# A change to a kernel

A Trainium2 kernel in raw Bass. Each change is traced through the code before it is run; then its result is given, and at the end why.

## The inputs

From the reference program:

~~~python
D_MODEL = 1024
BATCH = 1
SEQ = 256
DEPTH = 1
CHUNK = 64
D_MIX = D_MODEL
D_SSM = D_MIX // 2
SSM_GROUP = 16
N_SSM_GROUPS = D_SSM // SSM_GROUP
SSM_STATE = 64
D_ATT = D_MIX - D_SSM
HEAD_DIM = 64
N_HEADS = D_ATT // HEAD_DIM
Q_BLOCK = 128
N_EXPERTS = 64
TOP_K = 8
N_EXPERT_GROUPS = 8
TOPK_GROUPS = 4
D_EXPERT = 256
D_SHARED = 256
ROUTED_SCALE = 2.5
TOKEN_BLOCK = 128
EPS = 1e-6
DT_MIN = 1e-3
DT_MAX = 1e-1
LAMBDA_RE_MAX = -1e-4
kernel_name = "hymba_s5_stickbreak_moe_block"
_drawn_inputs = setup_inputs
def setup_inputs(seed: int = 0) -> dict:
    key = jax.random.key(seed)
    ks = jax.random.split(key, 32)
    f32 = jnp.float32
    L, G, P, H = DEPTH, N_SSM_GROUPS, SSM_STATE, SSM_GROUP
    nrm = lambda k, shape, s: jax.random.normal(k, shape, f32) * s
    gain = lambda k, shape: 1.0 + 0.01 * jax.random.normal(k, shape, f32)
    d_in = D_SSM + 3 * D_ATT
    return {
        "x": jax.random.normal(ks[0], (BATCH, SEQ, D_MODEL), f32),
        "g_mix": gain(ks[1], (L, D_MODEL)),
        "w_in": nrm(ks[2], (L, D_MODEL, d_in), D_MODEL ** -0.5),
        "lam_re": -0.5 + 0.01 * jax.random.normal(ks[3], (L, G, P), f32),
        "lam_im": jnp.pi * jnp.arange(P, dtype=f32)[None, None, :]
                  + 0.01 * jax.random.normal(ks[4], (L, G, P), f32),
        "b_re": nrm(ks[5], (L, G, P, H), (2.0 * H) ** -0.5),
        "b_im": nrm(ks[6], (L, G, P, H), (2.0 * H) ** -0.5),
        "c_re": nrm(ks[7], (L, G, H, P), (2.0 * P) ** -0.5),
        "c_im": nrm(ks[8], (L, G, H, P), (2.0 * P) ** -0.5),
        "d_skip": jax.random.normal(ks[9], (L, D_SSM), f32),
        "log_step": jax.random.uniform(ks[10], (L, G), f32, math.log(DT_MIN), math.log(DT_MAX)),
        "w_glu": nrm(ks[11], (L, D_SSM, D_SSM), D_SSM ** -0.5),
        "b_glu": nrm(ks[12], (L, D_SSM), 0.01),
        "g_q": gain(ks[13], (L, HEAD_DIM)),
        "g_k": gain(ks[14], (L, HEAD_DIM)),
        "g_out_ssm": gain(ks[15], (L, D_SSM)),
        "g_out_att": gain(ks[16], (L, D_ATT)),
        "w_out": nrm(ks[17], (L, D_MIX, D_MODEL), D_MIX ** -0.5),
        "g_ffn": gain(ks[18], (L, D_MODEL)),
        "w_router": nrm(ks[19], (L, D_MODEL, N_EXPERTS), D_MODEL ** -0.5),
        "router_bias": nrm(ks[20], (L, N_EXPERTS), 0.01),
        "e_w1": nrm(ks[21], (L, N_EXPERTS, D_MODEL, D_EXPERT), D_MODEL ** -0.5),
        "e_w3": nrm(ks[22], (L, N_EXPERTS, D_MODEL, D_EXPERT), D_MODEL ** -0.5),
        "e_w2": nrm(ks[23], (L, N_EXPERTS, D_EXPERT, D_MODEL), D_EXPERT ** -0.5),
        "s_w1": nrm(ks[24], (L, D_MODEL, D_SHARED), D_MODEL ** -0.5),
        "s_w3": nrm(ks[25], (L, D_MODEL, D_SHARED), D_MODEL ** -0.5),
        "s_w2": nrm(ks[26], (L, D_SHARED, D_MODEL), D_SHARED ** -0.5),
    }
def setup_inputs(seed=0):
    import zlib
    import numpy as np
    out = dict(_drawn_inputs(seed))
    spreads = {}
    factors = {}
    for name, (base, spread) in spreads.items():
        noise = np.random.default_rng([zlib.crc32(name.encode()), seed]).standard_normal(out[name].shape)
        drawn = base * np.exp(spread * noise) if base else spread * noise
        out[name] = __import__('jax').numpy.asarray(drawn.astype(out[name].dtype))
    for name, factor in factors.items():
        out[name] = (out[name] * factor).astype(out[name].dtype)
    return out
~~~

## The kernel

This version passes the check below. Parts that the changes do not touch are left out, as marked.

~~~python
from contextlib import ExitStack
import numpy as np
import concourse.bass as bass
from concourse import mybir
FP32 = mybir.dt.float32
BF16 = mybir.dt.bfloat16
I32 = mybir.dt.int32
ALU = mybir.AluOpType
ACT = mybir.ActivationFunctionType
AX = mybir.AxisListType
D = 1024
T = 256
DS = 512
KT = D // 128
G, P, H = 32, 64, 16
PR = G // 2
L = 8
C = T // L
NH, DH = 8, 64
# ... lines 20 to 28 stand in the diff
TWO_PI = 2 * np.pi
PI_DOWN = 3.1415925
ROUND_MAGIC = 12582912.0
RSQRT_MAGIC = 1597463007.0
def two_pi_parts():
    parts, rest = [], TWO_PI
    for bits in (10, 10, 24):
        scale = 2.0 ** (bits - 1 - np.floor(np.log2(abs(rest))))
        part = float(np.round(rest * scale) / scale)
        parts.append(float(np.float32(part)))
        rest -= parts[-1]
    return parts
def build(nc, I, out):
    ctx = ExitStack()
    with ctx:
        def sb(name, words, dt=FP32, parts=128):
            return ctx.enter_context(nc.sbuf_tensor(name, [parts, words], dt))
# ... lines 46 to 49 left out
        wreg = sb("wreg", 16384)
        acc = sb("acc", 2048)
        reg_a = sb("reg_a", 2048)
        reg_b = sb("reg_b", 2048)
        reg_c = sb("reg_c", 3072)
        reg_d = sb("reg_d", 2304)
        ident = sb("ident", 128)
        small = sb("small", 600)
        ps = [ctx.enter_context(nc.psum_tensor(f"bank{i}", [128, 512], FP32)) for i in range(8)]
        taken = {}
        def piece(region, words, size):
            at = taken.get(words, 0)
            taken[words] = at + size
            assert at + size <= region.shape[1], (words, at + size)
            return region[:, at:at + size]
# ... lines 65 to 99 left out
        hnC = reg_d[:, 0:2048].rearrange("p (k t) -> p k t", k=KT)
# ... lines 101 to 108 left out
        parts = [reg_c[:, 1024 * i:1024 * i + 1024].bitcast(BF16).rearrange("p (a k m) -> p a k m", a=2, k=KT)
# ... lines 110 to 112 left out
        sigt = reg_c[:, 0:1024].rearrange("p (m t) -> p m t", m=4)
        attE = [reg_d[:, 1152 * i:1152 * i + 384] for i in range(2)]
        attL = [reg_d[:, 1152 * i + 384:1152 * i + 768] for i in range(2)]
# ... lines 116 to 124 stand in the diff
        w_in = wreg[:, :].rearrange("p (n k c) -> p n k c", n=4, k=KT)
        w_out = wreg[:, 0:8192].rearrange("p (k n) -> p k n", k=KT)
# ... lines 127 to 134 stand in the diff
        rt = lambda n: piece(rt_region, "rt", n)
        rt_region = wreg[:, 8192:10240]
        w_rt = rt(KT * E).rearrange("p (k e) -> p k e", k=KT)
        two = lambda w: w.rearrange("p (a e) -> p a e", a=2)
        scores, biased, sel, repl, mask, gate_r = (two(rt(2 * E)) for _ in range(6))
# ... lines 140 to 145 left out
        mask_b = rt(E).bitcast(BF16).rearrange("p (a e) -> p a e", a=2)
        tri_b = rt(64).bitcast(BF16)
        ones_b = rt(64).bitcast(BF16)
        bias_bc = rt(E)
        lower = rt(64).rearrange("p (i j) -> p i j", i=NG)
        sm = lambda n: piece(small, "small", n)
        g_mix, g_ffn = sm(KT), sm(KT)
        gq, gk = sm(1), sm(1)
        g_os, g_oa, b_glu = sm(4), sm(4), sm(4)
        ones_col = sm(1)
        ssx, nm, ny, nt, nh = sm(2), sm(32), sm(32), sm(32), sm(32)
        ssqk = sm(32)
# ... lines 158 to 170 stand in the diff
        ident_ready negtri_ready iota_ready trib_ready onesb_ready lower_ready
        ones_ready ssx_ready xs_ready xT_even xT_odd xt_done spread_ready par_t_done par_evac ct_evac
        step_ready a_ready th_ready exps_ready u_done u_evac U_ready qk_done qk_evac qk_normed
        v_done v_evac gq_ready qkT_done qkT_act qkT_dve
        Et_ready Bbar_ready G_ready E_done E_act E_dve K_done K_evac diag_ready T_zero T_dma V_done S_ready
# ... lines 176 to 185 stand in the diff
        def chunked(ap):
            return ap.rearrange("p (c q a) -> p a q c", q=4, a=2)
        block = ctx.enter_context(nc.Block())
        @block.sync
        def _(sp):
# ... lines 191 to 216 left out
            sp.dma_start(g_ffn, I["g_ffn"].rearrange("o (p k) -> (o p) k", k=KT)).then_inc(S["gains_in"], 16)
# ... lines 218 to 226 left out
            for w, n in enumerate(("s_w1", "s_w3")):
                sp.dma_start(sh13[:, w], I[n].rearrange("o (p k) f -> (o p) k f", k=KT)).then_inc(S["sh_in"], 16)
            sp.dma_start(sh2, I["s_w2"].rearrange("o (p j) n -> (o p) j n", j=2)).then_inc(S["sh_in"], 16)
# ... lines 230 to 268 stand in the diff
            sp.wait_ge(S["out_done"], 64)
        @block.gpsimd
        def _(pool):
            n = [0]
            def step(ins):
                n[0] += 1
                ins.then_inc(S["pool_chain"], 1)
                pool.wait_ge(S["pool_chain"], n[0])
            step(nc.gpsimd.memset(ident[:, :], 0.0))
            nc.gpsimd.affine_select(out=ident[:, :], in_=ident[:, :], compare_op=ALU.not_equal, fill=1.0,
                                    base=0, pattern=[[-1, 128]], channel_multiplier=1).then_inc(S["ident_ready"], 1)
            nc.gpsimd.memset(Tm, 0.0).then_inc(S["T_zero"], 1)
# ... lines 281 to 287 stand in the diff
                nc.gpsimd.affine_select(out=d, in_=d, compare_op=ALU.is_gt, fill=0.0, base=0,
                                        pattern=[[0, 2], [1, 128]], channel_multiplier=-1).then_inc(S[done], 1)
# ... lines 290 to 297 left out
            step(nc.gpsimd.memset(tri_b, 1.0))
            nc.gpsimd.affine_select(out=tri_b, in_=tri_b, compare_op=ALU.is_gt, fill=0.0, base=0,
                                    pattern=[[1, 128]], channel_multiplier=-1).then_inc(S["trib_ready"], 1)
            nc.gpsimd.memset(ones_b, 1.0).then_inc(S["onesb_ready"], 1)
# ... lines 302 to 307 stand in the diff
        @block.tensor
        def _(pe):
            def mm(out_, lhsT, rhs, start=True, stop=True, **kw):
                return nc.tensor.matmul(out_, lhsT, rhs, start=start, stop=stop, **kw)
# ... lines 312 to 314 left out
            for k in range(KT):
                for a in range(2):
                    last = nc.tensor.transpose(ps[k][:, 128 * a:128 * a + 128], xsv[:, a, k, :], ident[:, :])
# ... lines 318 to 321 left out
            for n, t in enumerate((prm, prm2, prm3)):
                nc.tensor.transpose(ps[7][:, 16 * n:16 * n + 16], t[0:PR, :], ident[0:PR, 0:PR])
            nc.tensor.transpose(ps[7][0:16, 64:96], dS[0:G, :], ident[0:G, 0:G]).then_inc(S["par_t_done"], 1)
# ... lines 325 to 394 left out
            def add_logs(h):
# ... lines 396 to 399 left out
                mm(z[:, 256:384], negtri[:, :], Lm[:, 256:384], False, True, skip_group_check=True).then_inc(S["zi_done"], 1)
# ... lines 401 to 469 left out
            for a in range(2):
                for hf in range(2):
# ... lines 472 to 477 left out
                    last.then_inc(S["ops_done"], 1)
# ... lines 479 to 486 left out
            for a in range(2):
                for k in range(KT):
                    last = mm(ps[7][:, E * a:E * a + E], hn2T[:, k, 128 * a:128 * a + 128], w_rt[:, k, :], k == 0, k == KT - 1)
            last.then_inc(S["lg_done"], 1)
            pe.wait_ge(S["sh_in"], 48)
            for a in range(2):
                for k in range(KT):
                    last = mm(ps[a][:, :], hn2T[:, k, 128 * a:128 * a + 128], sh13[:, :, k, :], k == 0, k == KT - 1)
                last.then_inc(S["sh_up"], 1)
            pe.wait_ge(S["mask_ready"], 1)
            pe.wait_ge(S["trib_ready"], 1)
            pe.wait_ge(S["onesb_ready"], 1)
# ... lines 499 to 598 stand in the diff
                return nc.scalar.activation(out_, in_, ACT.Copy, scale=scale)
            act.wait_ge(S["x_in"], 64)
# ... lines 601 to 603 left out
            for k in range(1, KT, 2):
                act.wait_ge(S["xt_done"], k + 1)
                copy(hnC[:, k, :], ps[k][:, 0:256], scale=g_mix[:, k:k + 1])
                copy(chunked(hnT[:, k, :]), ps[k][:, 0:256].rearrange("p (a q c) -> p a q c", a=2, q=4),
                     scale=g_mix[:, k:k + 1]).then_inc(S["xT_odd"], 1)
            for i in range(2):
                act.wait_ge(S["par_t_done"], 2 + i)
                for half in range(2):
                    src = ps[5 + i][64 * half:64 * half + 64, :].rearrange("p (r i h) -> p r i h", r=PR, i=2)[:, :, half, :]
                    copy(Ct[i][64 * half:64 * half + 64, :, :], src).then_inc(S["ct_evac"], 1)
            uvv = uev.rearrange("p (g a h) -> p a g h", g=G, a=2)
            for a in range(2):
                act.wait_ge(S["u_done"], a + 1)
                copy(uvv[:, a], ps[a][:, :].rearrange("p (g h) -> p g h", g=G)).then_inc(S["u_evac"], 1)
# ... lines 618 to 624 left out
            nc.scalar.activation(cosv, th, ACT.Sin, scale=0.5).then_inc(S["exps_ready"], 1)
            for n in (0, 1):
                for a in range(2):
# ... lines 628 to 630 left out
                    copy(qk[:, a, 512 * n:512 * n + 512], bank[:, :]).then_inc(S["qk_evac"], 1)
            for n in range(0, 8, 2):
                act.wait_ge(S["E_done"], n + 1)
                copy(Em[:, 512 * n:512 * n + 512], ps[0][:, :]).then_inc(S["E_act"], 1)
# ... lines 635 to 639 left out
            for a in range(2):
                act.wait_ge(S["v_done"], a + 1)
                copy(v[:, a, :], ps[6 + a][:, :]).then_inc(S["v_evac"], 1)
            act.wait_ge(S["gq_ready"], 1)
            for n in (0, 1):
                act.wait_ge(S["qkT_done"], n + 1)
                copy(qT[:, 2 * n:2 * n + 2, :], ps[2 + n][:, :].rearrange("p (m t) -> p m t", m=2), scale=gq).then_inc(S["qkT_act"], 1)
# ... lines 647 to 656 left out
            def evac_pv(m):
# ... lines 658 to 660 left out
                copy(mixT[:, 4 + m, :].rearrange("p (a q c) -> p a q c", a=2, q=4), src, scale=g_oa[:, m:m + 1]).then_inc(S["pv_act"], 1)
# ... lines 662 to 673 left out
            copy(mixT[:, 0:2, :], ps[0][:, :].rearrange("p (m t) -> p m t", m=2)).then_inc(S["yT_act"], 1)
# ... lines 675 to 682 left out
            for k in range(1, KT, 2):
                act.wait_ge(S["hT_done"], k + 1)
                copy(hn2T[:, k, :], ps[k][:, 0:256], scale=g_ffn[:, k:k + 1]).then_inc(S["hT_act"], 1)
            act.wait_ge(S["lg_done"], 1)
            nc.scalar.activation(scores, ps[7][:, 0:2 * E].rearrange("p (a e) -> p a e", a=2), ACT.Sigmoid).then_inc(S["scores_ready"], 1)
            copy(parts[0], hs).then_inc(S["p1_ready"], 1)
            act.wait_ge(S["rest_ready"], 1)
            copy(parts[1], rest).then_inc(S["p2_ready"], 1)
            for a in range(2):
                act.wait_ge(S["sh_up"], a + 1)
                nc.scalar.activation(silu_o[a], ps[a][:, 0:256], ACT.Silu).then_inc(S["sh_silu"], 1)
# ... lines 694 to 734 stand in the diff
            def step(ins):
                n[0] += 1
                ins.then_inc(S["dve_chain"], 1)
                dve.wait_ge(S["dve_chain"], n[0])
            def tt(out_, a, b, op):
                return nc.vector.tensor_tensor(out_, a, b, op)
            def ts(out_, a, s1, op0, s2=None, op1=ALU.bypass):
                return nc.vector.tensor_scalar(out_, a, s1, s2, op0, op1)
            def stt(out_, a, s1, b, op0, op1):
                return nc.vector.scalar_tensor_tensor(out=out_, in0=a, scalar=s1, in1=b, op0=op0, op1=op1)
            def rsqrt_of_mean(ss, w, count):
                m, y, t = nm[:, 0:w], ny[:, 0:w], nt[:, 0:w]
                step(ts(m, ss, 1.0 / count, ALU.mult, EPS, ALU.add))
                ts(nh[:, 0:w], m, -0.5, ALU.mult)
                step(ts(y.bitcast(I32), m.bitcast(I32), -0.5, ALU.mult, RSQRT_MAGIC, ALU.add))
                for _ in range(3):
                    step(tt(t, y, y, ALU.mult))
                    step(tt(t, t, nh[:, 0:w], ALU.mult))
                    step(stt(y, t, 1.5, y, ALU.add, ALU.mult))
                return y
            def cmul(outs, x, y, tmps, done=step):
# ... lines 756 to 758 left out
                tt(tc, x[0], y[1], ALU.mult)
                step(tt(td, x[1], y[0], ALU.mult))
# ... lines 761 to 768 stand in the diff
            for a in range(2):
                ts(xs[:, a, :], acc[:, D * a:D * a + D], y[:, a:a + 1], ALU.mult).then_inc(S["xs_ready"], 1)
# ... lines 771 to 774 left out
            for k in range(0, KT, 2):
                dve.wait_ge(S["xt_done"], k + 1)
                ts(hnC[:, k, :], ps[k][:, 0:256], g_mix[:, k:k + 1], ALU.mult)
                ts(chunked(hnT[:, k, :]), ps[k][:, 0:256].rearrange("p (a q c) -> p a q c", a=2, q=4),
                   g_mix[:, k:k + 1], ALU.mult).then_inc(S["xT_even"], 1)
            dve.wait_ge(S["par_t_done"], 1)
            ts(lr, ps[7][:, 0:16], -1e-4, ALU.min)
# ... lines 782 to 787 left out
            ts(rho, mag, float(L), ALU.mult).then_inc(S["a_ready"], 1)
# ... lines 789 to 793 left out
            ts(th, th, PI_DOWN, ALU.min, -PI_DOWN, ALU.max).then_inc(S["th_ready"], 1)
# ... lines 795 to 847 left out
            products(GmV, Ct, list(range(L + 1)), -1, 0).then_inc(S["G_ready"], 1)
# ... lines 849 to 859 left out
            ts(gq, gq, float(DH) ** -0.5, ALU.mult).then_inc(S["gq_ready"], 1)
# ... lines 861 to 881 left out
            tt(Kv[:, :, 0:H], Kv[:, :, 0:H], Kdiag, ALU.add).then_inc(S["diag_ready"], 1)
# ... lines 883 to 906 left out
            tt(s3[5][:, :, 1:C], s3[6][:, :, 0:w], s3[7][:, :, 0:w], ALU.add).then_inc(S["S_ready"], 1)
            for n_ in (2, 3):
                dve.wait_ge(S["qkT_done"], n_ + 1)
                ts(kT[:, 2 * n_ - 4:2 * n_ - 2, :], ps[2 + n_][:, :].rearrange("p (m t) -> p m t", m=2), gk, ALU.mult).then_inc(S["qkT_dve"], 1)
            def clamp(h):
# ... lines 912 to 914 left out
                ts(attE[h % 2], ps[2 + h % 4][:, 0:384], 80.0, ALU.min).then_inc(S["zc_ready"], 1)
# ... lines 916 to 931 left out
            def add_projection(a, hf, bank, col):
                part = acc[:, D * a + 512 * hf:D * a + 512 * hf + 512]
                return stt(part, bank[:, :], rso[:, col + a:col + a + 1], part, ALU.mult, ALU.add)
            for a in range(2):
                for hf in range(2):
                    dve.wait_ge(S["opa_done"], 2 * a + hf + 1)
# ... lines 938 to 948 left out
            for m in range(4):
                ts(mixT[:, m, :], mixT[:, m, :], g_os[:, m:m + 1], ALU.mult).then_inc(S["ys_ready"], 1)
# ... lines 951 to 955 left out
            for a in range(2):
                for hf in range(2):
                    dve.wait_ge(S["ops_done"], 2 * a + hf + 1)
# ... lines 959 to 963 left out
            for a in range(2):
                ts(hs[:, a], acc[:, D * a:D * a + D].rearrange("p (m k) -> p k m", k=KT), y[:, a:a + 1], ALU.mult).then_inc(S["hs_ready"], 1)
            for k in range(0, KT, 2):
                dve.wait_ge(S["hT_done"], k + 1)
                ts(hn2T[:, k, :], ps[k][:, 0:256], g_ffn[:, k:k + 1], ALU.mult).then_inc(S["hT_dve"], 1)
            dve.wait_ge(S["scores_ready"], 1)
# ... lines 970 to 982 left out
            step(tt(gt_c, gt_c, eq_c, ALU.add))
            step(nc.vector.tensor_reduce(rk1, gt_c, AX.X, ALU.add))
            step(ts(gmask, rk1, float(TOPG), ALU.is_lt))
            step(ts(rk1, gmask, -1.0, ALU.add, BIG, ALU.mult))
# ... lines 987 to 989 left out
            step(tt(s4, s4, rk1.unsqueeze(3).to_broadcast([128, 2, NG, GE]), ALU.add))
# ... lines 991 to 993 left out
            step(tt(mask, repl, sel, ALU.not_equal))
            nc.vector.tensor_copy(mask_b, mask).then_inc(S["mask_ready"], 1)
            step(tt(gate_r, scores, mask, ALU.mult))
            step(nc.vector.tensor_reduce(gsum, gate_r, AX.X, ALU.add))
# ... lines 998 to 1076 stand in the diff
def kernel(**inputs):
    import numpy as _np
    import concourse.bacc as _bacc
# ... lines 1080 to 1087 left out
    out = nc.dram_tensor("out_h", (1, T, D), FP32, kind="ExternalOutput").ap()
# ... lines 1089 to 1091 left out
~~~

## The check

Each version is built for the chip and then run in the instruction-level simulator with its race detector on. The run must end, and the outputs must be finite and agree with the reference within bounds. A version can fail by a data race, a semaphore race, a deadlock, NaN or inf, wrong values, a read of memory that it has not written, or a refusal by the build. The simulator fills memory that was never written with NaN and refuses most reads of bytes that still belong to an earlier tile. The race detector takes semaphore waits and drains, with what follows from them, as order. Queue order serves between TensorE's matmuls and transposes, except in the row-tile case below; on another engine it does not order a compute instruction's write after an earlier compute instruction's read, whatever the distance. It also counts as data races, when nothing orders them, two engines on one PSUM bank and 32-partition quadrant, reads included; two matmuls from different row tiles of one tiling mode into one bank and quadrant; and two Pool instructions in which different Q7 cores both read or both write the same 16 partitions, the cores being counted from each operand's start partition. A wait on an engine's compute instruction covers its earlier compute instructions. Most reads of SBUF or PSUM bytes last written under another tensor's name are refused, padding included.

## Change 1, to the kernel above

~~~diff
--- before.py
+++ after.py
@@ -20,9 +20,13 @@
 E, TOPK, NG, GE, TOPG = 64, 8, 8, 8, 4
 F = 256
 SLOTS = 64
-EB = 8
+EB = 4
 NB = E // EB
 NPAIR = EB // 2
+MAX_EXTRA = 32
+assert MAX_EXTRA % EB == 0 and MAX_EXTRA >= T * TOPK // (SLOTS + 1)
+COLS = E + MAX_EXTRA + EB
+MAX_ITER = NB + MAX_EXTRA // EB
 EPS = 1e-6
 ROUTED_SCALE = 2.5
 BIG = 3.0e38
@@ -116,9 +120,9 @@
         attW = [reg_d[:, 1152 * i + 768:1152 * i + 1152] for i in range(2)]
         sqtmp = reg_d[:, 0:2048]
         rest = reg_d[:, 0:2048].rearrange("p (a k m) -> p a k m", a=2, k=KT)
-        Pm = reg_d[:, 0:512].bitcast(BF16).rearrange("p (a e s) -> p a e s", a=2, e=EB)
-        PG = reg_d[:, 512:1536].rearrange("p (a e s) -> p a e s", a=2, e=EB)
-        GmT = reg_a[:, 0:1024].rearrange("p (n a t) -> p n a t", n=NPAIR, a=2)
+        Pm = reg_d[:, 0:256].bitcast(BF16).rearrange("p (a e s) -> p a e s", a=2, e=EB)
+        PG = reg_d[:, 256:768].rearrange("p (a e s) -> p a e s", a=2, e=EB)
+        GmT = reg_a[:, 0:512].rearrange("p (n a t) -> p n a t", n=NPAIR, a=2)
         silu_o = [reg_b[:, 256 * i:256 * i + 256] for i in range(2)]
         act_o = [reg_b[:, 512 + 256 * i:768 + 256 * i] for i in range(2)]
         actT = [reg_b[:, 1024 + 256 * i:1280 + 256 * i].rearrange("p (j s) -> p j s", j=2) for i in range(2)]
@@ -127,8 +131,8 @@
         w_glu = wreg[:, 8192:10240].rearrange("p (k n) -> p k n", k=4)
         sh13 = wreg[:, 10240:14336].rearrange("p (w k f) -> p w k f", w=2, k=KT)
         sh2 = wreg[:, 14336:16384].rearrange("p (j n) -> p j n", j=2)
-        xTg = wreg[:, 0:4096].rearrange("p (k s) -> p k s", k=KT)
-        ysb = wreg[:, 4096:8192].rearrange("p (n d) -> p n d", n=NPAIR)
+        xTg = wreg[:, 0:2048].rearrange("p (k s) -> p k s", k=KT)
+        ysb = wreg[:, 2048:4096].rearrange("p (n d) -> p n d", n=NPAIR)
         ringV = ring[:, :].rearrange("p (s w) -> p s w", s=4)
         slot13 = [ringV[:, s, 0:4096].rearrange("p (w k f) -> p w k f", w=2, k=KT) for s in range(4)]
         slot2 = [ringV[:, s, 4096:6144].rearrange("p (j n) -> p j n", j=2) for s in range(4)]
@@ -158,13 +162,18 @@
         sso = sm(4)
         rso = sm(4)
         iota = sm(SLOTS)
-        PADE = E + EB
-        pos = sm(2 * PADE).rearrange("p (a e) -> p a e", a=2)
-        gate = sm(2 * PADE).rearrange("p (a e) -> p a e", a=2)
-        passes = small[:, taken["small"]:taken["small"] + 1].bitcast(I32)
-        taken["small"] += 1
-        mx = sm(2)
+        gate = sm(2 * COLS).rearrange("p (a e) -> p a e", a=2)
+        pos = reg_d[:, 2048:2048 + 2 * COLS].rearrange("p (a e) -> p a e", a=2)
+        n_iter = sm(1).bitcast(I32)
         gsum = sm(2)
+        rx_region = wreg[:, 4096:8192]
+        rx = lambda n: piece(rx_region, "rx", n)
+        pgT = rx(4 * 128)[0:E].rearrange("p (w a t) -> p w a t", w=2, a=2)
+        cnt, more, first, extra_its = rx(1), rx(1), rx(1), rx(1)
+        more_b = rx(1).bitcast(BF16)[:, 0:1]
+        depth, selx, offs = rx(MAX_EXTRA), rx(MAX_EXTRA), rx(MAX_EXTRA)
+        iota_x, e_col, ones_f = rx(MAX_EXTRA), rx(1), rx(128)
+        experts = rx(MAX_EXTRA).bitcast(I32)
         pos_b, gate_b = sm(2 * EB), sm(2 * EB)
         pos_b, gate_b = (w.rearrange("p (a e) -> p a e", a=2) for w in (pos_b, gate_b))
         names = """x_in gm_in params_in gains_in b_in c_in wu_in wq_in wk_in wv_in wo_in glu_in sh_in wr_in bias_in
@@ -176,10 +185,10 @@
         z_done zc_ready e_ready ln_ready sp_ready L_ready zi_done w_ready wm_ready pv_done pv_act
         y5_done y5_gelu ytok_ready yT_done yT_act yT_dve zg_done sig_ready sqs_ready ys_ready sso_done sso_evac
         opa_done ops_done h_ready ssh_ready hs_ready hT_done hT_act hT_dve p1_ready rest_ready p2_ready
-        parts_ready lg_done scores_ready mask_ready pos_done route_ready pbuilt
-        slots_chain pos_moved dve_chain pool_chain sh_up sh_silu sh_act sh_T sh_actT shd_done shared_added sh_done
+        parts_ready lg_done scores_ready mask_ready pos_done slots_ready pgT_done pgT_evac selx_ready
+        extra_done route_ready P_ready PG_ready slots_copied rx_ready cnt_done first_done dve_chain pool_chain sh_up sh_silu sh_act sh_T sh_actT shd_done acc_added
         gath_done xa xd gt_done gm_act gm_dve up_done silu_done act_ready t_done actT_ready down_done ya yd
-        comb_mm comb_done out_done""".split()
+        comb_mm out_done""".split()
         S = {n: sem(n) for n in names}
         w13_in = [sem(f"w13_in{s}") for s in range(4)]
         w2_in = [sem(f"w2_in{s}") for s in range(4)]
@@ -230,39 +239,34 @@
             w1v = I["e_w1"].rearrange("o e (p k) f -> (o e) p (k f)", k=KT)
             w3v = I["e_w3"].rearrange("o e (p k) f -> (o e) p (k f)", k=KT)
             w2v = I["e_w2"].rearrange("o e (p j) n -> (o e) p (j n)", j=2)
-            def load_pair(b, p, n=None):
-                if n is not None:
-                    sp.wait_ge(S["up_done"], n - 1)
-                for i in range(2):
-                    s = 2 * (p % 2) + i
-                    e = b * EB + (2 * p + i)
-                    sp.dma_start(ringV[:, s, 0:2048], w1v[bass.ds(e, 1)].rearrange("o p w -> (o p) w")).then_inc(w13_in[s], 16)
-                    sp.dma_start(ringV[:, s, 2048:4096], w3v[bass.ds(e, 1)].rearrange("o p w -> (o p) w")).then_inc(w13_in[s], 16)
-                if n is not None:
-                    sp.wait_ge(S["down_done"], n - 1)
-                for i in range(2):
-                    s = 2 * (p % 2) + i
-                    e = b * EB + (2 * p + i)
-                    sp.dma_start(ringV[:, s, 4096:6144], w2v[bass.ds(e, 1)].rearrange("o p w -> (o p) w")).then_inc(w2_in[s], 16)
+            def load_batch(experts_of, b=None):
+                for p in range(NPAIR):
+                    if b is not None:
+                        sp.wait_ge(S["up_done"], (b - 1) * NPAIR + (p + 1))
+                    for s in (2 * p, 2 * p + 1):
+                        e = experts_of[s]
+                        sp.dma_start(ringV[:, s, 0:2048], w1v[bass.ds(e, 1)].rearrange("o p w -> (o p) w")).then_inc(w13_in[s], 16)
+                        sp.dma_start(ringV[:, s, 2048:4096], w3v[bass.ds(e, 1)].rearrange("o p w -> (o p) w")).then_inc(w13_in[s], 16)
+                for p in range(NPAIR):
+                    if b is not None:
+                        sp.wait_ge(S["down_done"], (b - 1) * NPAIR + (p + 1))
+                    for s in (2 * p, 2 * p + 1):
+                        e = experts_of[s]
+                        sp.dma_start(ringV[:, s, 4096:6144], w2v[bass.ds(e, 1)].rearrange("o p w -> (o p) w")).then_inc(w2_in[s], 16)
             sp.wait_ge(S["y5_done"], 2)
-            load_pair(0, 0)
-            load_pair(0, 1)
+            load_batch(list(range(EB)))
             sp.wait_ge(S["zg_done"], 4)
             sp.dma_start(w_rt, I["w_router"].rearrange("o (p k) e -> (o p) k e", k=KT)).then_inc(S["wr_in"], 16)
             sp.dma_start(bias_bc, I["router_bias"].to_broadcast([128, E])).then_inc(S["bias_in"], 16)
-            with sp.Fori(0, NB - 1) as b:
-                for p, nb in ((2, b), (3, b), (0, b + 1), (1, b + 1)):
-                    load_pair(nb, p, nb * NPAIR + p)
-            for p in (2, 3):
-                load_pair(NB - 1, p, (NB - 1) * NPAIR + p)
+            with sp.Fori(1, NB) as b:
+                load_batch([b * EB + s for s in range(EB)], b)
             sp.wait_ge(S["route_ready"], 1)
-            n_pass = sp.value_load(passes[0:1, :], min_val=1, max_val=4)
-            with sp.If(n_pass > 1):
-                with sp.Fori(1, n_pass) as r:
-                    with sp.Fori(0, NB) as b:
-                        for p in range(NPAIR):
-                            load_pair(b, p, (r * NB + b) * NPAIR + p)
-            sp.wait_ge(S["comb_done"], n_pass * (NB * 4) + 1)
+            n_it = sp.value_load(n_iter[0:1, :], min_val=NB, max_val=MAX_ITER)
+            with sp.If(n_it > NB):
+                with sp.Fori(NB, n_it) as b:
+                    load_batch([sp.value_load(experts[0:1, bass.ds(b * EB - (E - s), 1)], min_val=0, max_val=E - 1)
+                                for s in range(EB)], b)
+            sp.wait_ge(S["acc_added"], n_it * 4 + 4)
             ov = out.rearrange("o (c q a) d -> q c (o a d)", q=4, a=2)
             for q in range(4):
                 sp.dma_start(ov[q], acc[32 * q:32 * q + 32, :]).then_inc(S["out_done"], 16)
@@ -281,7 +285,7 @@
             step(nc.gpsimd.memset(negtri[:, :], -1.0))
             nc.gpsimd.affine_select(out=negtri[:, :], in_=negtri[:, :], compare_op=ALU.is_ge, fill=0.0,
                                     base=0, pattern=[[-1, 128]], channel_multiplier=1).then_inc(S["negtri_ready"], 1)
-            nc.gpsimd.iota(iota, pattern=[[1, SLOTS]], base=0, channel_multiplier=0,
+            nc.gpsimd.iota(iota, pattern=[[1, SLOTS]], base=1, channel_multiplier=0,
                            allow_small_or_imprecise_dtypes=True).then_inc(S["iota_ready"], 1)
             def causal(buf, done):
                 d = buf.rearrange("p (b t) -> p b t", b=3)[:, 0::2, :]
@@ -302,6 +306,12 @@
             step(nc.gpsimd.memset(lower, 1.0))
             nc.gpsimd.affine_select(out=lower, in_=lower, compare_op=ALU.is_gt, fill=0.0, base=0,
                                     pattern=[[1, NG], [-1, NG]], channel_multiplier=0).then_inc(S["lower_ready"], 1)
+            pool.wait_ge(S["ops_done"], 4)
+            nc.gpsimd.iota(iota_x, pattern=[[1, MAX_EXTRA]], base=0, channel_multiplier=0,
+                           allow_small_or_imprecise_dtypes=True)
+            nc.gpsimd.iota(e_col, pattern=[[0, 1]], base=0, channel_multiplier=1,
+                           allow_small_or_imprecise_dtypes=True)
+            nc.gpsimd.memset(ones_f, 1.0).then_inc(S["rx_ready"], 1)
             pool.wait_ge(S["p2_ready"], 1)
             pool.wait_ge(S["rest_ready"], 1)
             nc.gpsimd.tensor_tensor(parts[2], rest, parts[1], ALU.subtract).then_inc(S["parts_ready"], 1)
@@ -499,100 +509,122 @@
             mm(ps[6][:, 0:E], tri_b, mask_b[:, 0, :])
             mm(ps[6][:, E:2 * E], tri_b, mask_b[:, 1, :], True, False)
             mm(ps[6][:, E:2 * E], ones_b, mask_b[:, 0, :], False, True)
-            mm(ps[6][:, 2 * E:3 * E], ones_b, mask_b[:, 0, :], True, False)
-            mm(ps[6][:, 2 * E:3 * E], ones_b, mask_b[:, 1, :], False, True).then_inc(S["pos_done"], 1)
+            mm(ps[6][0:E, 2 * E:2 * E + 1], mask_b[:, 0, :], ones_b[:, 0:1], True, False)
+            mm(ps[6][0:E, 2 * E:2 * E + 1], mask_b[:, 1, :], ones_b[:, 0:1], False, True).then_inc(S["pos_done"], 1)
+            pe.wait_ge(S["cnt_done"], 1)
+            mm(ps[6][0:E, 2 * E + 1:2 * E + 2], tri_b[0:E, 0:E], more_b[0:E, :])
+            mm(ps[6][:, 2 * E + 2:2 * E + 3], ones_b[0:E, :], more_b[0:E, :]).then_inc(S["first_done"], 1)
+            pe.wait_ge(S["slots_ready"], 1)
+            for w, t in enumerate((pos, gate)):
+                for a in range(2):
+                    last = nc.tensor.transpose(ps[7][0:E, 256 * w + 128 * a:256 * w + 128 * a + 128], t[:, a, 0:E], ident[:, :])
+            last.then_inc(S["pgT_done"], 1)
             for a in range(2):
                 pe.wait_ge(S["sh_act"], a + 1)
                 av = act_o[a].rearrange("p (m j) -> p j m", j=2)
                 for j in range(2):
                     last = nc.tensor.transpose(ps[4 + a][:, 128 * j:128 * j + 128], av[:, j, :], ident[:, :])
                 last.then_inc(S["sh_T"], 1)
+            pe.wait_ge(S["selx_ready"], 1)
+            pe.wait_ge(S["pgT_evac"], 1)
+            pe.wait_ge(S["rx_ready"], 1)
+            X = MAX_EXTRA
+            for a in range(2):
+                mm(ps[6][:, X * a:X * a + X], pgT[:, 0, a, :], selx[0:E, :], True, False)
+                mm(ps[6][:, X * a:X * a + X], ones_f[0:E, :], offs[0:E, :], False, True)
+                mm(ps[6][:, X * (2 + a):X * (3 + a)], pgT[:, 1, a, :], selx[0:E, :])
+            mm(ps[6][0:1, 4 * X:5 * X], e_col[0:E, :], selx[0:E, :]).then_inc(S["extra_done"], 1)
             for a in range(2):
                 pe.wait_ge(S["sh_actT"], a + 1)
                 if a:
-                    pe.wait_ge(S["shared_added"], 2)
+                    pe.wait_ge(S["acc_added"], 2)
                 for hf in range(2):
                     for j in range(2):
                         last = mm(ps[2 + hf][:, :], actT[a][:, j, :], sh2[:, j, 512 * hf:512 * hf + 512], j == 0, j == 1)
                     last.then_inc(S["shd_done"], 1)
             pe.wait_ge(S["route_ready"], 1)
+            def gather_slices(n):
+                for k in (2 * n, 2 * n + 1):
+                    o = ps[6 + n % 2][:, 256 * (k % 2):256 * (k % 2) + 256]
+                    for a in range(2):
+                        for w in range(3):
+                            last = mm(o, parts[w][:, a, k, :], Pm[:, a], a + w == 0, a + w == 3)
+                last.then_inc(S["gath_done"], 1)
             def up(it, p):
                 for i in range(2):
-                    pe.wait_ge(w13_in[2 * (p % 2) + i], (it * 2 + (p // 2 + 1)) * 32)
+                    pe.wait_ge(w13_in[2 * p + i], it * 32 + 32)
                 for k in range(KT):
                     for i in range(2):
                         e = 2 * p + i
-                        last = mm(ps[p % 2][64 * i:64 * i + 64, :], xTg[:, k, SLOTS * e:SLOTS * e + SLOTS],
-                                  slot13[2 * (p % 2) + i][:, :, k, :], k == 0, k == KT - 1)
+                        last = mm(ps[p][64 * i:64 * i + 64, :], xTg[:, k, SLOTS * e:SLOTS * e + SLOTS],
+                                  slot13[e][:, :, k, :], k == 0, k == KT - 1)
                 last.then_inc(S["up_done"], 1)
             def turn(it, p):
-                n = it * NPAIR + p
-                pe.wait_ge(S["act_ready"], n + 1)
-                av = act_o[p % 2].rearrange("p (m j) -> p j m", j=2)
+                pe.wait_ge(S["act_ready"], it * NPAIR + (p + 1))
+                av = act_o[p].rearrange("p (m j) -> p j m", j=2)
                 for j in range(2):
-                    last = nc.tensor.transpose(ps[4 + p % 2][:, 128 * j:128 * j + 128], av[:, j, :], ident[:, :])
+                    last = nc.tensor.transpose(ps[4 + p][:, 128 * j:128 * j + 128], av[:, j, :], ident[:, :])
                 last.then_inc(S["t_done"], 1)
             def down(it, p):
-                n = it * NPAIR + p
-                pe.wait_ge(S["actT_ready"], n + 1)
+                pe.wait_ge(S["actT_ready"], it * NPAIR + (p + 1))
                 for i in range(2):
-                    pe.wait_ge(w2_in[2 * (p % 2) + i], (it * 2 + (p // 2 + 1)) * 16)
+                    pe.wait_ge(w2_in[2 * p + i], it * 16 + 16)
                 if p:
-                    pe.wait_ge(S["ya"], n)
-                    pe.wait_ge(S["yd"], n)
+                    pe.wait_ge(S["ya"], it * NPAIR + p)
+                    pe.wait_ge(S["yd"], it * NPAIR + p)
                 for hf in range(2):
                     for j in range(2):
                         for i in range(2):
-                            last = mm(ps[2 + hf][64 * i:64 * i + 64, :], actT[p % 2][:, j, 64 * i:64 * i + 64],
-                                      slot2[2 * (p % 2) + i][:, j, 512 * hf:512 * hf + 512], j == 0, j == 1)
+                            last = mm(ps[2 + hf][64 * i:64 * i + 64, :], actT[p][:, j, 64 * i:64 * i + 64],
+                                      slot2[2 * p + i][:, j, 512 * hf:512 * hf + 512], j == 0, j == 1)
                 last.then_inc(S["down_done"], 1)
-            def batch(r, b):
-                it = r * NB + b
-                pe.wait_ge(S["pbuilt"], r * (NB + 1) + b + 1)
-                pe.wait_ge(S["comb_done"], it * 4 + 1)
-                for k in range(KT):
-                    if k >= 2:
-                        pe.wait_ge(S["xa" if k % 2 == 0 else "xd"], it * 4 + k // 2)
-                    for a in range(2):
-                        for n in range(3):
-                            last = mm(ps[6 + k % 2][:, :], parts[n][:, a, k, :], Pm[:, a], a + n == 0, a + n == 3)
-                    last.then_inc(S["gath_done"], 1)
+            pe.wait_ge(S["P_ready"], 1)
+            gather_slices(0)
+            gather_slices(1)
+            pe.wait_ge(S["xa"], 1)
+            gather_slices(2)
+            pe.wait_ge(S["xd"], 1)
+            gather_slices(3)
+            n_it = pe.value_load(n_iter[0:1, :], min_val=NB, max_val=MAX_ITER)
+            with pe.Fori(0, n_it) as it:
+                pe.wait_ge(S["xa"], it * 2 + 2)
+                pe.wait_ge(S["xd"], it * 2 + 2)
+                up(it, 0)
+                pe.wait_ge(S["PG_ready"], it + 1)
                 for a in range(2):
-                    pe.wait_ge(S["xa" if a == 0 else "xd"], it * 4 + 4)
                     for n in range(NPAIR):
-                        last = nc.tensor.transpose(ps[6 + a][:, 128 * n:128 * n + 128],
+                        last = nc.tensor.transpose(ps[4 + a][:, 256 + 128 * n:384 + 128 * n],
                                                    PG[:, a, 2 * n:2 * n + 2, :], ident[:, :])
                     last.then_inc(S["gt_done"], 1)
-                up(it, 0)
                 up(it, 1)
                 turn(it, 0)
-                up(it, 2)
+                pe.wait_ge(S["P_ready"], it + 2)
+                pe.wait_ge(S["acc_added"], it * 4 + 4)
+                gather_slices(0)
+                gather_slices(1)
                 down(it, 0)
                 turn(it, 1)
-                up(it, 3)
+                pe.wait_ge(S["xa"], it * 2 + 3)
+                gather_slices(2)
+                pe.wait_ge(S["xd"], it * 2 + 3)
+                gather_slices(3)
                 down(it, 1)
-                turn(it, 2)
-                turn(it, 3)
-                down(it, 2)
-                down(it, 3)
                 pe.wait_ge(S["gm_act"], it + 1)
                 pe.wait_ge(S["gm_dve"], it + 1)
-                pe.wait_ge(S["ya"], it * NPAIR + NPAIR)
-                pe.wait_ge(S["yd"], it * NPAIR + NPAIR)
-                for c in range(4):
-                    a, hf = c // 2, c % 2
-                    if c >= 2:
-                        pe.wait_ge(S["comb_done"], it * 4 + c)
+                pe.wait_ge(S["xa"], it * 2 + 4)
+                pe.wait_ge(S["xd"], it * 2 + 4)
+                for a in range(2):
                     for n in range(NPAIR):
-                        last = mm(ps[6 + c % 2][:, :], GmT[:, n, a, :], ysb[:, n, 512 * hf:512 * hf + 512], n == 0, n == NPAIR - 1)
-                    last.then_inc(S["comb_mm"], 1)
-            with pe.Fori(0, NB) as b:
-                batch(0, b)
-            n_pass = pe.value_load(passes[0:1, :], min_val=1, max_val=4)
-            with pe.If(n_pass > 1):
-                with pe.Fori(1, n_pass) as r:
-                    with pe.Fori(0, NB) as b:
-                        batch(r, b)
+                        if a == 0:
+                            pe.wait_ge(S["ya"], it * NPAIR + (n + 1))
+                            pe.wait_ge(S["yd"], it * NPAIR + (n + 1))
+                        for hf in range(2):
+                            if a == 1 and n == 0:
+                                pe.wait_ge(S["acc_added"], it * 4 + (5 + hf))
+                            last = mm(ps[6 + hf][:, :], GmT[:, n, a, :], ysb[:, n, 512 * hf:512 * hf + 512],
+                                      n == 0, n == NPAIR - 1)
+                            if n == NPAIR - 1:
+                                last.then_inc(S["comb_mm"], 1)
         @block.scalar
         def _(act):
             def copy(out_, in_, scale=1.0):
@@ -694,41 +726,38 @@
             for a in range(2):
                 act.wait_ge(S["sh_T"], a + 1)
                 copy(actT[a], ps[4 + a][:, 0:256].rearrange("p (j s) -> p j s", j=2)).then_inc(S["sh_actT"], 1)
+            def gathered(g, n):
+                act.wait_ge(S["gath_done"], g * 4 + (2 * n + 1))
+                for k in (4 * n, 4 * n + 1):
+                    last = copy(xTg[:, k, :], ps[6][:, 256 * (k % 2):256 * (k % 2) + 256], scale=g_ffn[:, k:k + 1])
+                last.then_inc(S["xa"], 1)
             def silu(it, p):
                 act.wait_ge(S["up_done"], it * NPAIR + (p + 1))
-                nc.scalar.activation(silu_o[p % 2], ps[p % 2][:, 0:256], ACT.Silu).then_inc(S["silu_done"], 1)
+                nc.scalar.activation(silu_o[p], ps[p][:, 0:256], ACT.Silu).then_inc(S["silu_done"], 1)
             def turned(it, p):
                 act.wait_ge(S["t_done"], it * NPAIR + (p + 1))
-                copy(actT[p % 2], ps[4 + p % 2][:, 0:256].rearrange("p (j s) -> p j s", j=2)).then_inc(S["actT_ready"], 1)
+                copy(actT[p], ps[4 + p][:, 0:256].rearrange("p (j s) -> p j s", j=2)).then_inc(S["actT_ready"], 1)
             def y_out(it, p):
                 act.wait_ge(S["down_done"], it * NPAIR + (p + 1))
                 copy(ysb[:, p, 0:512], ps[2][:, :]).then_inc(S["ya"], 1)
-            def batch(r, b):
-                it = r * NB + b
-                for k in range(0, KT, 2):
-                    act.wait_ge(S["gath_done"], it * KT + (k + 1))
-                    copy(xTg[:, k, :], ps[6][:, :], scale=g_ffn[:, k:k + 1]).then_inc(S["xa"], 1)
+            act.wait_ge(S["pgT_done"], 1)
+            act.wait_ge(S["ops_done"], 4)
+            copy(pgT, ps[7][0:E, :].rearrange("p (w a t) -> p w a t", w=2, a=2)).then_inc(S["pgT_evac"], 1)
+            gathered(0, 0)
+            gathered(0, 1)
+            act.wait_ge(S["route_ready"], 1)
+            n_it = act.value_load(n_iter[0:1, :], min_val=NB, max_val=MAX_ITER)
+            with act.Fori(0, n_it) as it:
+                silu(it, 0)
                 act.wait_ge(S["gt_done"], it * 2 + 1)
-                copy(GmT[:, :, 0, :], ps[6][:, :].rearrange("p (n t) -> p n t", n=NPAIR)).then_inc(S["gm_act"], 1)
-                silu(it, 0)
+                copy(GmT[:, :, 0, :], ps[4][:, 256:512].rearrange("p (n t) -> p n t", n=NPAIR)).then_inc(S["gm_act"], 1)
                 silu(it, 1)
                 turned(it, 0)
-                silu(it, 2)
+                gathered(it + 1, 0)
                 y_out(it, 0)
                 turned(it, 1)
-                silu(it, 3)
+                gathered(it + 1, 1)
                 y_out(it, 1)
-                turned(it, 2)
-                turned(it, 3)
-                y_out(it, 2)
-                y_out(it, 3)
-            with act.Fori(0, NB) as b:
-                batch(0, b)
-            n_pass = act.value_load(passes[0:1, :], min_val=1, max_val=4)
-            with act.If(n_pass > 1):
-                with act.Fori(1, n_pass) as r:
-                    with act.Fori(0, NB) as b:
-                        batch(r, b)
         @block.vector
         def _(dve):
             n = [0]
@@ -761,8 +790,6 @@
                 tt(outs[0], ta, tb, ALU.subtract)
                 done(tt(outs[1], tc, td, ALU.add))
             nc.vector.memset(negones[:, :], -1.0)
-            nc.vector.memset(pos[:, :, E:PADE], -1.0)
-            nc.vector.memset(gate[:, :, E:PADE], 0.0)
             nc.vector.memset(ones_col, 1.0).then_inc(S["ones_ready"], 1)
             dve.wait_ge(S["ssx_ready"], 2)
             y = rsqrt_of_mean(ssx, 2, D)
@@ -998,79 +1025,92 @@
             step(nc.vector.reciprocal(gsum, gsum))
             for a in range(2):
                 ts(gate[:, a, 0:E], gate_r[:, a, :], gsum[:, a:a + 1], ALU.mult, ROUTED_SCALE, ALU.mult)
+            for t in (pos, gate):
+                nc.vector.memset(t[:, :, E + MAX_EXTRA:COLS], 0.0)
             dve.wait_ge(S["pos_done"], 1)
-            step(nc.vector.reduce_max(mx[:, 0:1], ps[6][:, 2 * E:3 * E], AX.X))
-            step(stt(pos[:, :, 0:E], ps[6][:, 0:2 * E].rearrange("p (a e) -> p a e", a=2), 1.0, mask, ALU.add, ALU.mult))
-            step(ts(pos[:, :, 0:E], pos[:, :, 0:E], -1.0, ALU.add))
-            step(ts(mx[:, 1:2], mx[:, 0:1], float(SLOTS), ALU.is_gt, 1.0, ALU.add))
-            for most in (2 * SLOTS, 3 * SLOTS):
-                step(stt(mx[:, 1:2], mx[:, 0:1], float(most), mx[:, 1:2], ALU.is_gt, ALU.add))
-            nc.vector.tensor_copy(passes, mx[:, 1:2]).then_inc(S["route_ready"], 1)
+            tt_pos = stt(pos[:, :, 0:E], ps[6][:, 0:2 * E].rearrange("p (a e) -> p a e", a=2), 1.0, mask, ALU.add, ALU.mult)
+            tt_pos.then_inc(S["slots_ready"], 1)
+            dve.wait_ge(S["rx_ready"], 1)
+            step(nc.vector.tensor_copy(cnt[0:E, :], ps[6][0:E, 2 * E:2 * E + 1]))
+            step(ts(more[0:E, :], cnt[0:E, :], float(SLOTS), ALU.is_gt))
+            for most in range(2 * SLOTS, T, SLOTS):
+                step(stt(more[0:E, :], cnt[0:E, :], float(most), more[0:E, :], ALU.is_gt, ALU.add))
+            nc.vector.tensor_copy(more_b[0:E, :], more[0:E, :]).then_inc(S["cnt_done"], 1)
+            dve.wait_ge(S["first_done"], 1)
+            nc.vector.tensor_copy(first[0:E, :], ps[6][0:E, 2 * E + 1:2 * E + 2])
+            step(ts(extra_its, ps[6][:, 2 * E + 2:2 * E + 3], 1.0 / EB, ALU.mult, NB + 0.5 - 0.5 / EB, ALU.add))
+            ts(depth[0:E, :], iota_x[0:E, :], first[0:E, :], ALU.subtract)
+            step(ts(extra_its, extra_its, ROUND_MAGIC, ALU.add))
+            step(ts(extra_its, extra_its, ROUND_MAGIC, ALU.subtract))
+            nc.vector.tensor_copy(n_iter, extra_its)
+            step(ts(selx[0:E, :], depth[0:E, :], more[0:E, :], ALU.is_lt))
+            step(stt(selx[0:E, :], depth[0:E, :], 0.0, selx[0:E, :], ALU.is_ge, ALU.mult))
+            step(ts(depth[0:E, :], depth[0:E, :], -float(SLOTS), ALU.mult, -float(SLOTS), ALU.add))
+            tt(offs[0:E, :], depth[0:E, :], selx[0:E, :], ALU.mult).then_inc(S["selx_ready"], 1)
             dve.wait_ge(S["p1_ready"], 1)
             tt(rest, hs, parts[0], ALU.subtract).then_inc(S["rest_ready"], 1)
             for a in range(2):
                 dve.wait_ge(S["sh_silu"], a + 1)
                 tt(act_o[a], silu_o[a], ps[a][:, 256:512], ALU.mult).then_inc(S["sh_act"], 1)
-            def build_slots(n_built, b):
-                nc.vector.tensor_copy(pos_b, pos[:, :, bass.ds(b * EB, EB)])
-                nc.vector.tensor_copy(gate_b, gate[:, :, bass.ds(b * EB, EB)]).then_inc(S["slots_chain"], 1)
-                dve.wait_ge(S["slots_chain"], n_built * 2 + 1)
+            def place(g):
+                nc.vector.tensor_copy(gate_b, gate[:, :, bass.ds(g * EB, EB)])
+                nc.vector.tensor_copy(pos_b, pos[:, :, bass.ds(g * EB, EB)]).then_inc(S["slots_copied"], 1)
+                dve.wait_ge(S["slots_copied"], g + 1)
                 for a in range(2):
                     last = tt(Pm[:, a], iota.unsqueeze(1).to_broadcast([128, EB, SLOTS]),
                               pos_b[:, a].unsqueeze(2).to_broadcast([128, EB, SLOTS]), ALU.is_equal)
-                last.then_inc(S["slots_chain"], 1)
-                dve.wait_ge(S["slots_chain"], n_built * 2 + 2)
+                last.then_inc(S["P_ready"], 1)
+            def place_gates(g):
+                dve.wait_ge(S["P_ready"], g + 1)
                 for a in range(2):
                     last = tt(PG[:, a], Pm[:, a], gate_b[:, a].unsqueeze(2).to_broadcast([128, EB, SLOTS]), ALU.mult)
-                last.then_inc(S["pbuilt"], 1)
+                last.then_inc(S["PG_ready"], 1)
+            def gathered(g, n):
+                dve.wait_ge(S["gath_done"], g * 4 + (2 * n + 2))
+                for k in (4 * n + 2, 4 * n + 3):
+                    last = ts(xTg[:, k, :], ps[7][:, 256 * (k % 2):256 * (k % 2) + 256], g_ffn[:, k:k + 1], ALU.mult)
+                last.then_inc(S["xd"], 1)
             dve.wait_ge(S["parts_ready"], 1)
             dve.wait_ge(S["iota_ready"], 1)
-            build_slots(0, 0)
+            place(0)
+            place_gates(0)
+            dve.wait_ge(S["extra_done"], 1)
+            X = MAX_EXTRA
+            nc.vector.tensor_copy(pos[:, :, E:E + X], ps[6][:, 0:2 * X].rearrange("p (a k) -> p a k", a=2))
+            nc.vector.tensor_copy(gate[:, :, E:E + X], ps[6][:, 2 * X:4 * X].rearrange("p (a k) -> p a k", a=2))
+            nc.vector.tensor_copy(experts[0:1, :], ps[6][0:1, 4 * X:5 * X]).then_inc(S["route_ready"], 1)
             for a in range(2):
                 for hf in range(2):
                     dve.wait_ge(S["shd_done"], 2 * a + hf + 1)
                     part = acc[:, D * a + 512 * hf:D * a + 512 * hf + 512]
-                    tt(part, part, ps[2 + hf][:, :], ALU.add).then_inc(S["shared_added" if a == 0 else "sh_done"], 1)
-            dve.wait_ge(S["sh_done"], 2)
-            nc.vector.tensor_copy(mx[:, 0:1], mx[:, 1:2]).then_inc(S["comb_done"], 1)
+                    tt(part, part, ps[2 + hf][:, :], ALU.add).then_inc(S["acc_added"], 1)
+            gathered(0, 0)
+            gathered(0, 1)
             def activate(it, p):
                 dve.wait_ge(S["silu_done"], it * NPAIR + (p + 1))
-                tt(act_o[p % 2], silu_o[p % 2], ps[p % 2][:, 256:512], ALU.mult).then_inc(S["act_ready"], 1)
+                tt(act_o[p], silu_o[p], ps[p][:, 256:512], ALU.mult).then_inc(S["act_ready"], 1)
             def y_out(it, p):
                 dve.wait_ge(S["down_done"], it * NPAIR + (p + 1))
                 nc.vector.tensor_copy(ysb[:, p, 512:1024], ps[3][:, :]).then_inc(S["yd"], 1)
-            def batch(r, b):
-                it = r * NB + b
-                for k in range(1, KT, 2):
-                    dve.wait_ge(S["gath_done"], it * KT + (k + 1))
-                    ts(xTg[:, k, :], ps[7][:, :], g_ffn[:, k:k + 1], ALU.mult).then_inc(S["xd"], 1)
+            dve.wait_ge(S["route_ready"], 1)
+            n_it = dve.value_load(n_iter[0:1, :], min_val=NB, max_val=MAX_ITER)
+            with dve.Fori(0, n_it) as it:
+                dve.wait_ge(S["PG_ready"], it + 1)
+                place(it + 1)
+                activate(it, 0)
                 dve.wait_ge(S["gt_done"], it * 2 + 2)
-                nc.vector.tensor_copy(GmT[:, :, 1, :], ps[7][:, :].rearrange("p (n t) -> p n t", n=NPAIR)).then_inc(S["gm_dve"], 1)
-                activate(it, 0)
+                nc.vector.tensor_copy(GmT[:, :, 1, :], ps[5][:, 256:512].rearrange("p (n t) -> p n t", n=NPAIR)).then_inc(S["gm_dve"], 1)
+                place_gates(it + 1)
                 activate(it, 1)
-                build_slots(r * (NB + 1) + (b + 1), b + 1)
-                activate(it, 2)
+                gathered(it + 1, 0)
                 y_out(it, 0)
-                activate(it, 3)
+                gathered(it + 1, 1)
                 y_out(it, 1)
-                y_out(it, 2)
-                y_out(it, 3)
-                dve.wait_ge(S["comb_done"], it * 4 + 1)
+                dve.wait_ge(S["acc_added"], it * 4 + 4)
                 for c in range(4):
                     dve.wait_ge(S["comb_mm"], it * 4 + (c + 1))
                     part = acc[:, 512 * c:512 * c + 512]
-                    tt(part, part, ps[6 + c % 2][:, :], ALU.add).then_inc(S["comb_done"], 1)
-            with dve.Fori(0, NB) as b:
-                batch(0, b)
-            n_pass = dve.value_load(passes[0:1, :], min_val=1, max_val=4)
-            with dve.If(n_pass > 1):
-                with dve.Fori(1, n_pass) as r:
-                    dve.wait_ge(S["gt_done"], r * (NB * 2))
-                    ts(pos[:, :, 0:E], pos[:, :, 0:E], -float(SLOTS), ALU.add).then_inc(S["pos_moved"], 1)
-                    dve.wait_ge(S["pos_moved"], r)
-                    build_slots(r * (NB + 1), 0)
-                    with dve.Fori(0, NB) as b:
-                        batch(r, b)
+                    tt(part, part, ps[6 + c % 2][:, :], ALU.add).then_inc(S["acc_added"], 1)
 _INS = ["x", "g_mix", "w_in", "lam_re", "lam_im", "b_re", "b_im", "c_re", "c_im", "d_skip", "log_step", "w_glu",
         "b_glu", "g_q", "g_k", "g_out_ssm", "g_out_att", "w_out", "g_ffn", "w_router", "router_bias", "e_w1", "e_w3",
         "e_w2", "s_w1", "s_w3", "s_w2"]
~~~

### Trace

1. Hunks in order.
   - Constants: EB 8→4, so NB=16 and NPAIR=2. MAX_EXTRA=32, COLS=100, MAX_ITER=24.
   - Views: Pm, PG and GmT halve; xTg is `wreg[:, 0:2048]` and ysb `wreg[:, 2048:4096]`.
   - `small`: pos leaves for `reg_d[:, 2048:2248]`, gate grows, n_iter replaces passes. A new rx piece region is `wreg[:, 4096:8192]`.
   - Semaphores: slots_ready, pgT_done, selx_ready, extra_done, P_ready, PG_ready, acc_added and others.
   - SP: `load_batch` by expert list, then extra batches from `experts`.
   - Pool: iota base 1; iota_x, e_col, ones_f, rx_ready.
   - PE: counts and prefixes in ps[6], pos/gate transposes in ps[7], extra columns in ps[6], gathers two k per bank, PG transposes moved to ps[4]/ps[5] columns 256:512, one loop to n_it.
   - ACT and DVE: matching evacuations, routing tables, `place`, `place_gates`, loops to n_it.

2. Space. The changed `small` pieces were 144+144+1+2+2+32 words counting both batch buffers generously; they become 200+1+2+16, so `small` shrinks. rx takes 512+4+1+96+32+1+128+32=806 of 4096. pos ends at 2248 of reg_d's 2304. All fit.

3. Does rx overwrite live weights? `w_out` covers `wreg[:, 0:8192]`. Pool writes rx after `pool.wait_ge(S["ops_done"], 4)`, ACT writes pgT after its own `ops_done` wait, and DVE writes cnt after `rx_ready`. xTg is written after `gath_done`, later on PE than the w_out matmuls. This closes. pos lies over attW[1], whose PE readers precede `ops_done`, which DVE waits for before the norm.

4. Is the routing arithmetic right?
   - pos is (rank+1)·mask, and iota now runs 1..64, so an unselected 0 matches nothing.
   - cnt[e] comes from mask_b as lhsT against ones. `more` counts the thresholds 64, 128, 192, which gives the extra blocks.
   - tri_b is 1 where column > partition, so `first` is an exclusive prefix sum.
   - extra_its = x/4+16.375 before rounding: x=0 gives 16, x=1 gives 17, x=4 gives 17, x=5 gives 18. Correct.
   - At depth 0, offs=-64, so rank+1 from 65 to 128 becomes 1..64. Empty extra columns hold 0. The last `place(24)` reads columns 96:100, which were memset to 0.
   
   Values close.

5. Same-engine reads on DVE: `first` is copied without a wait, but the following `step` on extra_its waits on a later DVE instruction, which covers it. depth, n_iter and the pos stt are covered the same way. more_b reaches PE by `cnt_done`, offs and selx by `selx_ready`.

6. Banks in the routing phase. PE's second writes to ps[6] follow `cnt_done`, after DVE's stt and cnt reads. The extra matmuls follow `selx_ready`, after DVE's reads of first and extra_its. ps[7]: ACT's pgT copy is covered by `pgT_evac` before the gathers. The first gather into ps[6] follows `route_ready`, after DVE's three copies. Each accumulation group closes before the next `start` in that bank. These close.

7. Can the setup deadlock? PE waits cnt_done (DVE needs rx_ready, from Pool after ops_done), then slots_ready, then sh_act. sh_act needs ACT's sh_silu, which needs rest_ready; DVE gives that after first_done, already issued by PE. pgT_evac follows sh_T, which PE issued before waiting for it. extra_done needs only those. No cycle.

8. Loads. At b=1 SP waits up_done≥1 then 2, and down_done≥1 then 2; at b=15, 29 and 30. Each slot gets 32 on w13_in and 16 on w2_in per batch, and PE waits `it * 32 + 32` and `it * 16 + 16`. The next batch for a slot is issued only after its consumption, so no increment from another batch can fill the count. Extra: b=16 gives experts index 0..3, b=23 gives 28..31, within 32.

9. Gather counts. Slices 0..3 use banks 6,7,6,7. ACT waits 4g+1 and 4g+3, reading k=0,1 and 4,5; DVE waits 4g+2 and 4g+4, reading 2,3 and 6,7. In the loop at it=0, gathers 0 and 1 follow `acc_added`≥4; slice 2 waits xa≥3 and slice 3 waits xd≥3. The combine waits xa, xd≥4, then acc_added 5 and 6 for a=1, matching DVE's adds. At it=23 these become 96, 49, 50 and 97/98. SP's final 4·n_it+4 equals all adds. Pm is rewritten by `place(it+1)` after DVE's own wait for gath_done of slice 3; PG is rewritten after gt_done 2it+2. These close.

10. The moved PG transposes now share banks 4 and 5 with `turn`. What orders ACT's read of ps[4]?
    - PE writes `ps[4 + a][:, 256 + 128 * n:384 + 128 * n]`, incrementing gt_done. ACT then runs `copy(GmT[:, :, 0, :], ps[4][:, 256:512]...).then_inc(S["gm_act"], 1)`.
    - PE goes on through `up(it, 1)` to `turn(it, 0)`, which transposes into `ps[4 + p][:, 128 * j:128 * j + 128]` with p=0: ps[4], columns 0:256, all partitions.
    - Its only waits since are w13_in (SP loads) and `pe.wait_ge(S["act_ready"], it * NPAIR + (p + 1))`, at it=0 act_ready≥1.
    - act_ready 1 is DVE's `activate(0, 0)`, which waits silu_done≥1, i.e. ACT's `silu(0, 0)`. In ACT's program that silu comes before the gt_done wait and the GmT copy, so completion of the silu says nothing about the copy.
    - `pe.wait_ge(S["gm_act"], it + 1)` stands after `down(it, 1)`, too late for `turn(it, 0)`.

    So ACT's read of ps[4] and PE's write to ps[4] are unordered. The columns are disjoint, but the Trainium skill's PSUM page says a collision goes by bank and 32-partition quadrant, not by address, and the chip does not arbitrate. All four quadrants are shared.

11. Could an indirect path order them? DVE's instructions before `activate(it, 0)` are a PG_ready wait on itself and `place(it+1)`, neither hearing from ACT after silu(it,0). SP's waits in `load_batch` name only up_done and down_done, increments by PE. The matmuls of `up(it, 1)` leave a time gap, but between these two instructions the check counts only waits and drains and what follows from them. The suspicion stands for every iteration; at it=1 act_ready≥3 depends on silu_done≥3, again before that iteration's copy.

12. Bank 5: DVE's GmT copy precedes `activate(it, 1)` on DVE, and `turn(it, 1)` waits act_ready 2it+2, which covers the copy. Next iteration's PG transposes into ps[4] follow `down(it, 0)`'s wait on actT_ready, covering ACT's `turned`. Only bank 4 is exposed. ysb, actT and GmT reuse is covered by down_done, t_done and gt_done.

13. Weighing: routing arithmetic, space, loads and counts close, and no cycle appears. The one fault is step 10: in the first expert batch, ACT's GmT read of ps[4] against PE's `turn(0, 0)` write has no ordering wait. It holds on any schedule that a happens-before detector examines. The forecast is a data race in the form of a PSUM bank conflict; the remaining doubt is whether the detector demands overlap in time.

Verdict before the run: it fails with a data race (chance of passing: 10 in 100).

### Result

The version failed with a data race.

~~~text
PsumBankConflict: PSUM bank conflict (core 0): PE WRITE(bank4) and the earlier Activation READ(bank4) both use PSUM bank 4, partitions 0-31, and nothing orders them: the earlier instruction is Activation instruction #104 and engine PE is only synchronized with Activation instructions through #103.
Prior Instruction I-1481 : ACT Activation wait:S[gt_done]>=R[Activation_tmp_1476] out=[dt.float32@reg_a_set:[[2048, 128], [256, 2], [1, 128]]] in=[dt.float32@bank4_set+256:[[512, 128], [1, 256]], 0, 1, 0] func=ActivationFunctionType.Copy  update:S[gm_act]++1
Current Instruction I-1144 :  PE Matmult wait:S[act_ready]>=R[PE_tmp_1141] out=[dt.float32@bank4_set:[[512, 128], [1, 128]]] in=[dt.float32@ident_set:[[128, 128], [1, 128]], dt.float32@reg_b_set+512:[[2048, 128], [2, 128]]] start_tensor_calc=True stop_tensor_calc=True is_transpose=True tile_size=(128, 128) tile_position=(0, 0) 
~~~

## Trying a fix

Step 10 found this fault. In the message, I-1144 is `turn(0, 0)` writing bank 4 after its `act_ready` wait, and I-1481, Activation #104, is the `GmT` copy at offset 256. PE knows Activation only through #103. PE needs `gm_act` before `turn(it, 0)`.

~~~diff
--- before.py
+++ after.py
@@ -598,4 +598,5 @@
                     last.then_inc(S["gt_done"], 1)
                 up(it, 1)
+                pe.wait_ge(S["gm_act"], it + 1)
                 turn(it, 0)
                 pe.wait_ge(S["P_ready"], it + 2)
@@ -610,5 +611,4 @@
                 gather_slices(3)
                 down(it, 1)
-                pe.wait_ge(S["gm_act"], it + 1)
                 pe.wait_ge(S["gm_dve"], it + 1)
                 pe.wait_ge(S["xa"], it * 2 + 4)
~~~

The moved wait puts ACT's copy before the bank 4 write and still covers the combine. ACT reaches `gm_act` after `silu(it, 0)` and `gt_done`, both fed by PE work issued earlier, so no cycle arises. The count is one per iteration, and the next increment needs the next `gt_done`. Bank 5 is covered by `act_ready`. The remaining risk is a later fault in the extra iterations or left-out lines that the first stop hid. Chance of passing: 85 in 100.

The patched version passed the check.

The pass confirms that the moved `gm_act` wait orders ACT's copy before `turn(it, 0)` and that no deadlock or further fault shows in the simulator; the patched version was not run on a chip. The patch cures the fault and keeps the whole change. It gives up the overlap of that copy with `turn(it, 0)` and the PE work behind it. The printed lines show no other place to mend.

## Why change 1 failed

The rule is bank × 32-partition quadrant, given by the message and by the Trainium skill's PSUM page, so disjoint columns do not help. Before the change the PG transposes used `ps[6 + a]`, not the banks of `turn`, so `turn` needed no wait on the copy; the `gm_act` wait stood before the combine, which writes `ps[6]`. A chip is exposed too: by the Trainium skill such an overlap raises `PSUM_COLLISION` and can corrupt the read; no chip run shows whether the two overlap in time.

The trace in hindsight. The forecast before the first run was right, and step 10 decided it. Step 11 rightly rules out a path through DVE or SP, and step 12's "Only bank 4 is exposed" agrees with the printed waits and with the pass of the patched version, which adds no wait for bank 5. The recounts hold: rx 806 words, pos ending at 2248, 16.375 in the iteration count, and 96, 49, 50 and 97/98 at it=23. The result settles step 13's doubt: the message speaks of what PE is "synchronized with", so no overlap in time was needed. Step 3's claim about the PE readers of attW[1] rests on left-out lines. No second fault showed.

To carry over. When a transpose's output moves into the unused columns of a PSUM bank that another stage writes in the same quadrants, check that some wait before that stage's write covers the evacuating engine's read, since a signal derived from an earlier instruction of that engine does not.
